# A change to a kernel

A Trainium2 kernel in raw Bass. Each change is traced through the code before it is run; then its result is given, and at the end why.

## The inputs

From the reference program:

~~~python
D_MODEL = 1024
BATCH = 1
SEQ = 256
DEPTH = 2
HEAD_DIM = 64
MLA_HEADS = 8
MLA_Q_RANK = 192
MLA_KV_RANK = 128
MLA_NOPE = 64
MLA_ROPE = 32
MLA_V = 64
ROPE_THETA = 10000.0
FOX_HEADS = 8
DSA_HEADS = 8
IDX_HEADS = 8
IDX_DIM = 32
DSA_MAX_TOPK = 256
N_BRANCH = 3
BRANCH_WIDTH = MLA_HEADS * MLA_V
D_FF = 2816
CONV_WIDTH = 3
Q_BLOCK = 128
LN_EPS = 1e-5
RMS_EPS = 1e-6
DEEPNORM_ALPHA = (2 * DEPTH) ** 0.25
DEEPNORM_BETA = (8 * DEPTH) ** -0.25
SPLIT_SIZES = (
    MLA_Q_RANK, MLA_KV_RANK, MLA_ROPE,
    FOX_HEADS * HEAD_DIM, FOX_HEADS * HEAD_DIM, FOX_HEADS * HEAD_DIM, FOX_HEADS,
    DSA_HEADS * HEAD_DIM, HEAD_DIM, HEAD_DIM,
    IDX_HEADS * IDX_DIM, IDX_DIM, IDX_HEADS,
    N_BRANCH * D_MODEL,
)
D_IN = sum(SPLIT_SIZES)
kernel_name = 'hybrid_mla_fox_dsa_deepnorm'
_drawn_inputs = setup_inputs
def setup_inputs(seed: int = 0) -> dict:
    key = jax.random.key(seed)
    ks = jax.random.split(key, 20)
    f32 = jnp.float32
    nrm = lambda k, shape, scale: jax.random.normal(k, shape, f32) * scale
    x = nrm(ks[0], (BATCH, SEQ, D_MODEL), 1.0)
    start = jax.random.randint(ks[1], (BATCH, 1), 0, 1024, dtype=jnp.int32)
    positions = start + jnp.arange(SEQ, dtype=jnp.int32)[None, :]
    w_in = nrm(ks[2], (DEPTH, D_MODEL, D_IN), D_MODEL ** -0.5)
    b_gate = nrm(ks[3], (DEPTH, N_BRANCH, D_MODEL), 0.02)
    b_forget = 1.0 + 3.0 * jax.random.uniform(ks[4], (DEPTH, FOX_HEADS), f32)
    mla_q_norm = 1.0 + nrm(ks[5], (DEPTH, MLA_Q_RANK), 0.02)
    mla_kv_norm = 1.0 + nrm(ks[6], (DEPTH, MLA_KV_RANK), 0.02)
    mla_w_uq = nrm(ks[7], (DEPTH, MLA_Q_RANK, MLA_HEADS * (MLA_NOPE + MLA_ROPE)), MLA_Q_RANK ** -0.5)
    mla_w_ukv = nrm(ks[8], (DEPTH, MLA_KV_RANK, MLA_HEADS * (MLA_NOPE + MLA_V)), MLA_KV_RANK ** -0.5)
    w_branch = nrm(ks[9], (DEPTH, N_BRANCH, BRANCH_WIDTH, D_MODEL), DEEPNORM_BETA * BRANCH_WIDTH ** -0.5)
    w_out = nrm(ks[10], (DEPTH, D_MODEL, D_MODEL), DEEPNORM_BETA * D_MODEL ** -0.5)
    ln1_g = 1.0 + nrm(ks[11], (DEPTH, D_MODEL), 0.02)
    ln1_b = nrm(ks[12], (DEPTH, D_MODEL), 0.02)
    ffn_w_up = nrm(ks[13], (DEPTH, D_MODEL, 2 * D_FF), D_MODEL ** -0.5)
    ffn_conv_w = nrm(ks[14], (DEPTH, CONV_WIDTH, D_FF), CONV_WIDTH ** -0.5)
    ffn_conv_b = nrm(ks[15], (DEPTH, D_FF), 0.02)
    ffn_w_down = nrm(ks[16], (DEPTH, D_FF, D_MODEL), DEEPNORM_BETA * D_FF ** -0.5)
    ln2_g = 1.0 + nrm(ks[17], (DEPTH, D_MODEL), 0.02)
    ln2_b = nrm(ks[18], (DEPTH, D_MODEL), 0.02)
    return {'x': x, 'positions': positions, 'w_in': w_in, 'b_gate': b_gate, 'b_forget': b_forget,
            'mla_q_norm': mla_q_norm, 'mla_kv_norm': mla_kv_norm, 'mla_w_uq': mla_w_uq, 'mla_w_ukv': mla_w_ukv,
            'w_branch': w_branch, 'w_out': w_out, 'ln1_g': ln1_g, 'ln1_b': ln1_b,
            'ffn_w_up': ffn_w_up, 'ffn_conv_w': ffn_conv_w, 'ffn_conv_b': ffn_conv_b, 'ffn_w_down': ffn_w_down,
            'ln2_g': ln2_g, 'ln2_b': ln2_b}
def setup_inputs(seed=0):
    import zlib
    import numpy as np
    out = dict(_drawn_inputs(seed))
    spreads = {}
    factors = {'b_gate': 8.0, 'mla_q_norm': 8.0, 'mla_kv_norm': 8.0, 'ffn_conv_b': 8.0}
    for name, (base, spread) in spreads.items():
        noise = np.random.default_rng([zlib.crc32(name.encode()), seed]).standard_normal(out[name].shape)
        drawn = base * np.exp(spread * noise) if base else spread * noise
        out[name] = __import__('jax').numpy.asarray(drawn.astype(out[name].dtype))
    for name, factor in factors.items():
        out[name] = (out[name] * factor).astype(out[name].dtype)
    return out
~~~

## The kernel

This version passes the check below. Parts that the changes do not touch are left out, as marked.

~~~python
from contextlib import ExitStack
import numpy as np
import concourse.bass as bass
from concourse import mybir
F32 = mybir.dt.float32
F32R = mybir.dt.float32r
BF16 = mybir.dt.bfloat16
I32 = mybir.dt.int32
ACT = mybir.ActivationFunctionType
ALU = mybir.AluOpType
AX = mybir.AxisListType
P = 128
T = 256
NT = T // P
DM = 1024
KD = DM // P
H = 8
NB = 3
HD = 64
ROPE = 32
HALF = ROPE // 2
QK = HD + ROPE
QR = 192
KVR = 128
IH, IDIM = 8, 32
# ... lines 26 to 28 left out
DEPTH = 2
# ... lines 30 to 35 left out
TOK_COLS = [(C_CQ, QR + KVR + ROPE), (C_SV, HD), (C_FL, H), (C_IW, IH)]
Z_CQ, Z_CKV, Z_KR = 0, QR, QR + KVR
Z_SV, Z_FL, Z_IW = QR + KVR + ROPE, QR + KVR + ROPE + HD, QR + KVR + ROPE + HD + H
ZW = Z_IW + IH
PANEL = 2048
A_AT, FV_AT, FQ_AT, UQ_AT, FK_AT, KEYS_AT, IQ_AT, UKV_AT, SQ_AT = 0, 2, 4, 6, 7, 9, 10, 11, 12
GATE_AT = 14
BR_AT = GATE_AT + NB * KD // 2
OUT_AT = BR_AT + 2 * NB
UP_AT = OUT_AT + 4
DOWN_AT = UP_AT + FT
DOWN_K = [4, 3, 3, 3, 3, 3, 3]
NP = DOWN_AT + 2 * len(DOWN_K)
NGATED = 4
NHI, NLO = 4, 6
# ... lines 51 to 56 left out
SLOTS = NB * H
# ... lines 58 to 64 stand in the diff
B_TOK = ((0, 1), (2, 3))
# ... lines 66 to 68 left out
B_KV = ((0, 1), (2, 3))
B_CUM = 4
B_BIAS = (4, 5)
B_INDEX = (0, 1, 2, 3)
# ... lines 73 to 79 stand in the diff
FEATURE_NO = {p: sum(n for q, n in FEATURES if q < p) for p, _ in FEATURES}
# ... lines 81 to 87 stand in the diff
    feature_product=7, features_by_act=10, features_by_dve=5,
    latent_squares=1, latent_rms=1, latents_normed=1, latents_turned=1, latents_scaled=1, latents_hi=1, latents_lo=1,
    mla_q_product=1, mla_q_ready=NT, rotations_ready=1, queries_rotated=1, rotated=1, mla_kv_product=3,
# ... lines 91 to 99 stand in the diff
    merged_lo_ready=KD,
# ... lines 101 to 103 left out
def build_program(nc, x, positions, w_in, b_gate, b_forget, q_norm, kv_norm, w_uq, w_ukv, w_branch, w_out,
                  ln1_g, ln1_b, w_up, conv_w, conv_b, w_down, ln2_g, ln2_b, out):
    ctx = ExitStack()
    with ctx:
        def sb(name, shape, dt=F32):
            return ctx.enter_context(nc.sbuf_tensor(name, shape, dt))
        def sem(name):
            return ctx.enter_context(nc.semaphore(name))
# ... lines 112 to 117 stand in the diff
        s_x_hi_ready = sem("x_hi_ready")
        s_x_lo_ready = sem("x_lo_ready")
        s_vectors_turned = sem("vectors_turned")
        s_vectors_ready = sem("vectors_ready")
# ... lines 122 to 149 left out
        s_decay_spread = sem("decay_spread")
# ... lines 151 to 157 stand in the diff
        s_gate_ready = sem("gate_ready")
        s_head_turned = sem("head_turned")
        s_head_ready = sem("head_ready")
# ... lines 161 to 166 stand in the diff
        s_turned_odd_ready = sem("turned_odd_ready")
# ... lines 168 to 185 left out
        s_hidden_hi_ready = sem("hidden_hi_ready")
# ... lines 187 to 193 stand in the diff
        s_const = ctx.enter_context(nc.semaphore("constants_ready"))
        s_setup = ctx.enter_context(nc.semaphore("setup_steps"))
# ... lines 196 to 201 stand in the diff
            return l > 0 and p in EARLY
        def turn_of(l, p):
            return l * NP + p - sum((m, q) < (l, p) for m in range(1, DEPTH) for q in EARLY)
        def slot_of(l, p, n):
            return n + p - A_AT if is_early(l, p) else turn_of(l, p) % n
# ... lines 207 to 212 left out
        ps = ctx.enter_context(nc.psum_tensor("ps", [P, 8, 512], F32))
# ... lines 214 to 217 left out
        x_tok = sb("x_tok", [P, NT, DM])
        xt_hi = sb("xt_hi", [P, KD, T], F32R)
        xt_lo = sb("xt_lo", [P, KD, T], F32R)
        ident = sb("ident", [P, P])
# ... lines 222 to 224 left out
        dist = sb("dist", [P, NT, T])
        cos = sb("cos_t", [P, NT, HALF])
        sin = sb("sin_t", [P, NT, HALF])
        ang = sb("ang", [P, NT, HALF])
        angc = sb("angc", [P, NT, HALF])
        vecs = sb("vecs", [P, P])
        vec_t = sb("vec_t", [P, P])
        bg2 = sb("bg2", [P, NB * KD])
        bfor = sb("bfor", [P, H])
        eps = sb("eps", [P, 2])
        with ExitStack() as over:
# ... lines 236 to 243 stand in the diff
        V_END = V_KN + 1
        def sized(stack):
            return lambda name, shape, dt=F32: stack.enter_context(nc.sbuf_tensor(name, shape, dt))
        with ExitStack() as att:
            sa = sized(att)
            z1 = sa("z1", [P, NT, ZW])
            gates_early = sa("gates_early", [P, SLOTS // 2, T])
            with ExitStack() as over:
                so = sized(over)
                rel_first = so("rel_first", [P, 4, T])
# ... lines 254 to 305 left out
        with ExitStack() as ffn:
# ... lines 307 to 320 left out
            scratch = sf("scratch", [P, 4])
            with ExitStack() as over:
                early_raw = over.enter_context(nc.sbuf_tensor("early_raw", [P, 2, 4 * ZW], F32))
            early_lo = sf("early_lo", [P, 2, 4 * ZW], F32R)
        with ExitStack() as start:
            ss = sized(start)
            pos_row = ss("pos_row", [P, T], I32)
            pos_col = ss("pos_col", [P, NT], I32)
            pos_f = ss("pos_f", [P, T])
            pos_c = ss("pos_c", [P, NT])
            freq = ss("freq", [P, HALF])
            turns = ss("turns", [P, NT, HALF])
        SPAN = (slice(0, P), slice(P, 3 * P))
        ROUND = 1.5 * 2 ** 23
        TWO_PI = (6.28125, 0.0019340515136718750, float(np.float32(2 * np.pi - 6.28125 - 0.0019340515136718750)))
        PI_BELOW = 3.1415925
# ... lines 337 to 339 left out
        def panel_raw(l, p):
            return early_raw[:, p - A_AT, :] if is_early(l, p) else raw[:, slot_of(l, p, NLO), :]
        def panel_lo(l, p):
            return early_lo[:, p - A_AT, :] if is_early(l, p) else w_lo[:, slot_of(l, p, NLO), :]
        def panel_hi(l, p):
            return early_hi[:, p - A_AT, :] if is_early(l, p) else w_hi[:, slot_of(l, p, NHI), :]
# ... lines 346 to 354 left out
        def even_slot_pair(s, lag):
            i, odd = divmod(s - lag, 2)
            return [i] if not odd and 0 <= i < PAIRS else []
# ... lines 358 to 363 left out
        def keys_values(c, t):
            src = ps[:, B_KV[c][t], :].rearrange("p (h n) -> p h n", n=2 * HD)
            k = k_tok[:, t, 4 * QK * c:4 * QK * (c + 1)].rearrange("p (h n) -> p h n", n=QK)
            v = v_tok[:, t, 4 * HD * c:4 * HD * (c + 1)].rearrange("p (h n) -> p h n", n=HD)
            return k[:, :, 0:HD], src[:, :, 0:HD], v, src[:, :, HD:2 * HD]
        def proj_psum(u):
            return ps[:, B_PROJ[u % len(B_PROJ)], 0:T]
# ... lines 371 to 380 stand in the diff
        def view(flat, k, ncol, k0=0, nk=None):
            nk = k - k0 if nk is None else nk
            return flat[:, 0:k * ncol].rearrange("p (k n) -> p k n", k=k)[:, k0:k0 + nk, :]
        def halves(l, p):
# ... lines 385 to 428 left out
            if p < DOWN_AT:
# ... lines 430 to 435 stand in the diff
                    for i in range(2)]
        def panel_extents(p):
# ... lines 438 to 445 left out
            if p >= DOWN_AT:
                return [(P, slice(0, 512 * DOWN_K[(p - DOWN_AT) % len(DOWN_K)]))]
            return [(P, slice(0, PANEL))]
# ... lines 449 to 469 stand in the diff
        def _(pe):
            def product(dst, a_hi, a_lo, b_hi, b_lo, first, last):
                pe.matmul(dst, a_hi, b_hi, start=first, stop=False)
                pe.matmul(dst, a_hi, b_lo, start=False, stop=False)
                return pe.matmul(dst, a_lo, b_hi, start=False, stop=last)
            def panel(l, p, k, ncol):
                pe.wait_ge(s_weights_lo, at("weights_lo", l, p + 1))
                return view(panel_hi(l, p), k, ncol), view(panel_lo(l, p), k, ncol)
            def token_half(l, p, t, k_of, nk, ncol, lhs, dst, first, last):
                whi, wlo = view(panel_hi(l, p), nk, ncol), view(panel_lo(l, p), nk, ncol)
# ... lines 480 to 484 left out
            def by_token(l, p, k_of, nk, ncol, lhs, banks, first, last):
                pe.wait_ge(s_weights_lo, at("weights_lo", l, p + 1))
                for t in range(NT):
                    yield t, token_half(l, p, t, k_of, nk, ncol, lhs, ps[:, banks[t], 0:ncol], first, last)
            def one_token_first(l, panels, lhs, turn):
                for t in range(NT):
                    for n, (p, c, k_of, nk, first, last) in enumerate(panels):
# ... lines 492 to 498 left out
                        if t == 1:
                            ins.then_inc(s_panel_used, 1)
                        elif last:
                            ins.then_inc(s_residual_product, 1)
            def keep_clock_up(bank, n):
                for _ in range(n):
# ... lines 505 to 514 stand in the diff
                                           ident[:])
# ... lines 516 to 525 stand in the diff
            def token_panel_half(l, t, chunk, half):
                first, ncol = ((A_AT, ZW), (FV_AT, H * HD))[chunk]
                if t == 0:
                    pe.wait_ge(s_weights_lo, at("weights_lo", l, first + half + 1))
                pe.wait_ge(s_x_lo_ready, at("x_lo_ready", l, 2 * t + half + 1))
# ... lines 531 to 646 left out
            def head_operands(l, h):
                if h == 0:
                    pe.wait_ge(s_rotated, at("rotated", l, 1))
                    pe.wait_ge(s_queries_rotated, at("queries_rotated", l, 1))
                    pe.wait_ge(s_features_by_act, at("features_by_act", l, 10))
                else:
                    pe.wait_ge(s_head_ready, at("head_ready", l, h))
                for t in range(NT):
                    pe.transpose(ps[0:QK, B_QK, P * t:P * t + P], q_tok[:, t, QK * h:QK * h + QK], ident[:])
                    ins = pe.transpose(ps[0:QK, B_QK, T + P * t:T + P * t + P], k_tok[:, t, QK * h:QK * h + QK], ident[:])
                ins.then_inc(s_head_turned, 1)
# ... lines 658 to 748 left out
            def turn_up(l, f):
                pe.wait_ge(s_up_tokens_ready, at("up_tokens_ready", l, UP_BY_TOKEN + f + 1))
                for i in range(2):
                    for t in range(NT):
                        ins = pe.transpose(ps[:, B_UP[f % len(B_UP)], T * i + P * t:T * i + P * t + P],
                                           u_tok[:, t, f, P * i:P * i + P], ident[:])
                ins.then_inc(s_up_turned, 1)
# ... lines 756 to 774 stand in the diff
# ... lines 775 to 780 left out
                    pe.wait_ge(s_vectors_ready, at("vectors_ready", l, 1))
# ... lines 782 to 798 left out
# ... lines 799 to 806 stand in the diff
                        scores(l, i)
                    for i in even_slot_pair(s, LAG_T):
# ... lines 809 to 840 left out
        def _(act):
            def split_hi(l, p):
                if l == DEPTH:
                    return
                act.wait_ge(loaded[slot_of(l, p, NLO)], loaded_count(l, p))
                if used_before(l, p, NHI):
                    act.wait_ge(s_panel_used, used_before(l, p, NHI))
                for n, cols in panel_extents(p):
                    ins = act.activation(panel_hi(l, p)[0:n, cols], panel_raw(l, p)[0:n, cols], ACT.Copy)
                ins.then_inc(s_weights_hi, 1)
# ... lines 851 to 894 left out
            def head_out(l, h):
                act.wait_ge(s_head_turned, at("head_turned", l, h + 1))
                if h >= 2:
                    act.wait_ge(s_scores_ready, at("scores_ready", l, 4 + h // 2))
                act.activation(qks[0:QK, h % 2, :, :], ps[0:QK, B_QK, :].rearrange("p (a t) -> p a t", a=2),
                               ACT.Copy).then_inc(s_head_ready, 1)
# ... lines 901 to 940 left out
            def load_vectors(l):
# ... lines 942 to 950 left out
                ):
                    act.dma_start(dst, src).then_inc(s_vecs, 16)
            def load_norm(l, g, b):
# ... lines 954 to 982 stand in the diff
# ... lines 983 to 1017 left out
                    if p == FV_AT + 1:
                        act.wait_ge(s_forget_logits_ready, at("forget_logits_ready", l, 1))
                        act.activation(fe[:], fe[:], ACT.Exp)
                        act.drain()
                        act.activation(fl[:], fe[:], ACT.Ln, bias=1.0).then_inc(s_forget_logs_ready, 1)
                features_out(l, SQ_AT + 1)
# ... lines 1024 to 1031 stand in the diff
                        softmax_exp(l, i, 0)
# ... lines 1033 to 1045 stand in the diff
                split_hi(l, OUT_AT + 1)
# ... lines 1047 to 1097 left out
                if l < DEPTH - 1:
# ... lines 1099 to 1106 stand in the diff
                dve.wait_ge(s_weights_hi, at("weights_hi", l, p + 1))
                for n, cols in panel_extents(p):
                    ins = dve.tensor_tensor(panel_lo(l, p)[0:n, cols], panel_raw(l, p)[0:n, cols],
                                            panel_hi(l, p)[0:n, cols].bitcast(F32), ALU.subtract)
                ins.then_inc(s_weights_lo, 1)
            def x_lo(l, j, t, half):
                dve.wait_ge(s_x_hi_ready, at("x_hi_ready", l, 4 * j + 2 * t + half + 1))
                dst, src = x_half(t, half)
# ... lines 1115 to 1175 left out
            def rotate_keys(l):
# ... lines 1177 to 1180 left out
                dve.tensor_copy(kt[:, :, :, HD:QK],
                                kr[:, :, None, :].broadcast_to([P, NT, H, ROPE])).then_inc(s_rotated, 1)
            def forget_logits(l):
                dve.drain()
                dve.tensor_tensor(fx[:], z1[:, :, Z_FL:Z_FL + H], bfor[:, None, :].broadcast_to([P, NT, H]), ALU.add)
                dve.drain()
                dve.scalar_tensor_tensor(fe[:], fx[:], -1.0, fx[:], ALU.mult, ALU.min).then_inc(s_forget_logits_ready, 1)
# ... lines 1188 to 1210 stand in the diff
                dve.match_replace(ixw[:, SPAN[t]], top8[:], ixw[:, SPAN[t]], TAKEN)
            def selection(l):
                dve.drain()
                dve.tensor_scalar(selm[:], ixw[:], (LOWEST + TAKEN) / 2, MASKED, ALU.is_gt, ALU.mult)
                dve.drain()
                dve.tensor_tensor(selm[:], selm[:], mask3[:], ALU.add)
            def row_least(l, i):
                b, j = divmod(i, 4)
                dve.wait_ge(s_scores_ready, at("scores_ready", l, i + 1))
                if i >= 2:
# ... lines 1221 to 1228 stand in the diff
                        src, dst = ps[:, B_S[a], SPAN[t]], prob[:, i % 2, a, SPAN[t]]
                        if b == DSA:
                            dve.scalar_tensor_tensor(dst, dist[:, t, 0:P * (t + 1)], 2.0 ** -(8 * (h + 1) / H), src,
                                                     ALU.mult, ALU.add)
                    if b == DSA:
                        dve.drain()
                    for t in range(NT):
                        src, dst = ps[:, B_S[a], SPAN[t]], prob[:, i % 2, a, SPAN[t]]
                        if b == DSA:
                            src = dst
                        if b == FOX:
                            more = decay_first[:, h, :] if t == 0 else decay[:, h, :]
                        else:
                            more = (None, mask3, selm)[b][:, SPAN[t]]
# ... lines 1243 to 1256 stand in the diff
            def outputs_lo(l, i):
                dve.wait_ge(s_outputs_hi_ready, at("outputs_hi_ready", l, i + 1))
                hi, lo = outputs(i)
                dve.tensor_tensor(lo, ps[:, B_O, 0:T], hi.bitcast(F32),
                                  ALU.subtract).then_inc(s_outputs_lo_ready, 1)
            def merge(l, q, tiles=range(4)):
                n, c = divmod(q, 2)
                if q == 0 and 0 in tiles:
                    dve.wait_ge(s_gate_ready, at("gate_ready", l, SLOTS))
                for jj in tiles:
                    u, gate = KD * n + 4 * c + jj, KD * W_BRANCH[n] + 4 * c + jj
                    if jj == 3:
                        dve.wait_ge(s_panel_used, at("panel_used", l, BR_AT + q + 1))
                    else:
                        dve.wait_ge(s_proj_product, at("proj_product", l, 3 * q + jj + 1))
                    if u >= KD + NGATED:
                        dve.wait_ge(s_merged_added, at("merged_added", l, u - KD - NGATED + 1))
                    dst = merged[:, u, :] if n == 0 else gated[:, u % NGATED, :]
                    dve.scalar_tensor_tensor(dst, gate_at(gate), 1.0, proj_psum(u), ALU.add,
                                             ALU.mult).then_inc(s_proj_gated, 1)
# ... lines 1277 to 1319 left out
            def hidden(l, f, buf, first):
# ... lines 1321 to 1323 left out
                dve.tensor_tensor(hf[:, buf, :], ge[:, buf, :], ps[:, B_UP[f % len(B_UP)], T:2 * T], ALU.mult).then_inc(s_hidden_ready, 1)
            def hidden_lo(l, f, buf):
# ... lines 1326 to 1331 stand in the diff
            dve.drain()
# ... lines 1333 to 1373 stand in the diff
                    if p in (FK_AT, FK_AT + 1):
                        fox_keys(l, p)
                    if p == KEYS_AT:
# ... lines 1377 to 1383 stand in the diff
                    if p == 1:
# ... lines 1385 to 1402 left out
                        log_forget(l)
# ... lines 1404 to 1430 stand in the diff
                merged_lo(l, 1)
                split_lo(l, OUT_AT + 1)
# ... lines 1433 to 1484 left out
        def _(pool):
# ... lines 1486 to 1492 left out
            pool.tensor_copy(ident_b[:], ident[:]).then_inc(s_const, 1)
# ... lines 1494 to 1496 left out
                                         pattern=[[-1, P]], channel_multiplier=1)
# ... lines 1498 to 1518 stand in the diff
                        pool.wait_ge(s_merged_added, at("merged_added", l, u - 2 * KD + 1))
                    pool.tensor_tensor(merged[:, u % KD, :], merged[:, u % KD, :], gated[:, u % NGATED, :],
                                       ALU.add).then_inc(s_merged_added, 1)
# ... lines 1522 to 1533 left out
~~~

## The check

Each version is built for the chip and then run in the instruction-level simulator with its race detector on. The run must end, and the outputs must be finite and agree with the reference within bounds. A version can fail by a data race, a semaphore race, a deadlock, NaN or inf, wrong values, a read of memory that it has not written, or a refusal by the build. The simulator fills memory that was never written with NaN and refuses most reads of bytes that still belong to an earlier tile.

## Change 1, to the kernel above

~~~diff
--- before.py
+++ after.py
@@ -58,7 +58,7 @@
 PAIRS = SLOTS // 2
 FOX, MLA, DSA = 0, 1, 2
 W_BRANCH = (1, 0, 2)
-LAG_S, LAG_E, LAG_T, LAG_V = 2, 3, 4, 5
+LAG_S, LAG_E, LAG_T, LAG_V = 1, 2, 3, 4
 LAST_SLOT = 2 * (PAIRS - 1) + LAG_V
 HEAD_ROWS = (HD, QK, HD)
 B_S, B_PT, B_GATE, B_O, B_QK = (0, 1), (2, 3), (4, 5), 6, 7
@@ -73,7 +73,7 @@
 B_PROJ = (4, 5, 7)
 B_R = ((2, 3), (0, 1))
 B_X = ((4, 5), (6, 7))
-B_VEC = 3
+B_VEC = (4, 3)
 B_UP = (6, 7, 4, 5)
 B_UP_TOK = (2, 0, 4)
 FEATURES = ((FQ_AT, 2), (FQ_AT + 1, 2), (FK_AT, 2), (FK_AT + 1, 2), (KEYS_AT, 1), (IQ_AT, 2), (SQ_AT, 2), (SQ_AT + 1, 2))
@@ -81,7 +81,7 @@
 FEATURE_TILES = sum(n for _, n in FEATURES)
 BY_DVE = {FK_AT, FK_AT + 1, KEYS_AT}
 PER = dict(
-    weights_hi=NP, weights_lo=NP, panel_used=NP,
+    weights_hi=NP, weights_lo=NP, panel_used=NP, first_hi=1, first_lo=1,
     x_ready_0=4, x_ready_1=4, x_turned=4 * NT, x_hi_ready=4 * NT, x_lo_ready=4 * NT,
     vectors_turned=1, vectors_ready=1, gate_bias_ready=1,
     tokens_product=2, tokens_even_ready=2, tokens_odd_ready=2,
@@ -91,9 +91,9 @@
     mla_kv_even_ready=2, mla_kv_odd_ready=2,
     forget_logits_ready=1, forget_logs_ready=1, log_forgets_ready=1, decay_product=1, decay_ready=1,
     decay_turned=4, decay_spread=4, decay_masked=1,
-    index_product=NT, index_relu_ready=NT, index_head_added=NT, index_masked=NT, selection_ready=1,
+    index_product=NT, index_relu_ready=NT, index_masked=NT, selection_ready=1,
     gate_product=SLOTS // 2, gate_ready=SLOTS, head_turned=H, head_ready=H,
-    scores_ready=PAIRS, maxima_ready=SLOTS, probs_ready=SLOTS, probs_normed=SLOTS,
+    scores_ready=PAIRS, maxima_ready=SLOTS, probs_ready=SLOTS, sums_inverted=PAIRS, probs_normed=SLOTS,
     probs_turned=SLOTS, turned_even_ready=PAIRS, turned_odd_ready=PAIRS,
     pair_output=PAIRS, outputs_hi_ready=PAIRS, outputs_lo_ready=PAIRS,
     proj_product=NB * KD * 3 // 4, proj_gated=NB * KD, merged_added=(NB - 1) * KD, merged_hi_ready=KD,
@@ -112,6 +112,8 @@
         s_weights_hi = sem("weights_hi")
         s_weights_lo = sem("weights_lo")
         s_panel_used = sem("panel_used")
+        s_first_hi = sem("first_hi")
+        s_first_lo = sem("first_lo")
         s_x_ready_0 = sem("x_ready_0")
         s_x_ready_1 = sem("x_ready_1")
         s_x_turned = sem("x_turned")
@@ -151,7 +153,6 @@
         s_decay_masked = sem("decay_masked")
         s_index_product = sem("index_product")
         s_index_relu_ready = sem("index_relu_ready")
-        s_index_head_added = sem("index_head_added")
         s_index_masked = sem("index_masked")
         s_selection_ready = sem("selection_ready")
         s_gate_product = sem("gate_product")
@@ -161,6 +162,7 @@
         s_scores_ready = sem("scores_ready")
         s_maxima_ready = sem("maxima_ready")
         s_probs_ready = sem("probs_ready")
+        s_sums_inverted = sem("sums_inverted")
         s_probs_normed = sem("probs_normed")
         s_probs_turned = sem("probs_turned")
         s_turned_even_ready = sem("turned_even_ready")
@@ -187,7 +189,8 @@
         s_hidden_lo_ready = sem("hidden_lo_ready")
         loaded = [ctx.enter_context(nc.semaphore(f"w_loaded{i}")) for i in range(NLO + len(EARLY))]
         s_in = ctx.enter_context(nc.semaphore("inputs_loaded"))
-        s_x_in = [ctx.enter_context(nc.semaphore(f"x_loaded{t}")) for t in range(NT)]
+        s_first_in = ctx.enter_context(nc.semaphore("first_half_loaded"))
+        s_x_in = [ctx.enter_context(nc.semaphore(f"x_loaded{t}")) for t in range(NT + 1)]
         s_vecs = ctx.enter_context(nc.semaphore("vectors_loaded"))
         s_gb = ctx.enter_context(nc.semaphore("norm_vectors_loaded"))
         s_keys_copied = ctx.enter_context(nc.semaphore("keys_copied"))
@@ -196,6 +199,8 @@
         s_out = ctx.enter_context(nc.semaphore("outputs_stored"))
         def at(name, l, count):
             return l * PER[name] + count
+        def normed(l, j, half):
+            return 4 * l + 2 * j + half - 1
         def later(l, p, n):
             return divmod(l * NP + p + n, NP)
         def is_early(l, p):
@@ -236,8 +241,6 @@
             early_hi = over.enter_context(nc.sbuf_tensor("early_hi", [P, 2, PANEL], F32R))
         ot_hi = sb("ot_hi", [P, 8, T], F32R)
         ot_lo = sb("ot_lo", [P, 8, T], F32R)
-        waited = sb("waited", [P, NT + 1])
-        taken = sb("taken", [P, NT + PAIRS])
         V_CW, V_CB, V_BG = 0, 3 * FT, 4 * FT
         V_QN = V_BG + NB * KD
         V_KN = V_QN + 2
@@ -371,10 +374,12 @@
         def feature_psum(p, i):
             return ps[:, B_FEAT[(FEATURE_NO[p] + i) % 2], 0:T]
         inv_freq = (np.float32(THETA) ** (-np.arange(HALF, dtype=np.float32) / np.float32(HALF))).astype(np.float32)
-        def loads(p):
-            return 2 if p != KEYS_AT and p not in (A_AT, A_AT + 1) else 3 if p == KEYS_AT else 2 + len(TOK_COLS) - 1
+        def loads(l, p):
+            if p in (A_AT, A_AT + 1):
+                return len(TOK_COLS) + (1 if (l, p) != (0, 0) else 0)
+            return 3 if p == KEYS_AT else 2
         def loaded_count(l, p):
-            return 16 * sum(loads(g % NP) for g in range(l * NP + p + 1)
+            return 16 * sum(loads(*divmod(g, NP)) for g in range(l * NP + p + 1)
                             if slot_of(*divmod(g, NP), NLO) == slot_of(l, p, NLO))
         def weight_rows(w, l, r0, nr, c0, ncol):
             return w[bass.ds(l, 1), r0:r0 + nr, c0:c0 + ncol].rearrange("a (k p) n -> p (a k) n", p=P)
@@ -430,6 +435,13 @@
                 return up_halves(l, s, p - UP_AT)
             c, g = divmod(p - DOWN_AT, len(DOWN_K))
             return cut(w_down, P * sum(DOWN_K[:g]), DOWN_K[g], 512 * c, 512)
+        def first_panel(half):
+            panel, rows, to = view(panel_raw(0, A_AT), 4, ZW), 256 * half, 0
+            pieces = []
+            for c, n in TOK_COLS:
+                pieces.append((panel[:, 2 * half:2 * half + 2, to:to + n], weight_rows(w_in, 0, rows, 256, c, n)))
+                to += n
+            return pieces
         def up_halves(l, s, f):
             return [(view(s, KD, 2 * P)[:, :, P * i:P * i + P],
                      w_up[bass.ds(l, 1), :, bass.ds(f * P + DFF * i, P)].rearrange("a (k p) n -> p (a k) n", p=P))
@@ -449,21 +461,27 @@
         block = ctx.enter_context(nc.Block())
         @block.sync
         def _(sp):
-            for t in range(NT):
-                sp.dma_start(x_tok[:, t, :], x[0, P * t:P * t + P, :]).then_inc(s_x_in[t], 16)
+            for half in range(2):
+                cols = slice(512 * half, 512 * half + 512)
+                sp.dma_start(x_tok[:, 0, cols], x[0, 0:P, cols]).then_inc(s_x_in[half], 16)
+            for dst, src in first_panel(0)[:2]:
+                sp.dma_start(dst, src).then_inc(s_first_in, 16)
+            for dst, src in first_panel(1):
+                sp.dma_start(dst, src).then_inc(loaded[slot_of(0, 0, NLO)], 16)
+            sp.dma_start(x_tok[:, 1, :], x[0, P:2 * P, :]).then_inc(s_x_in[2], 16)
             for l in range(DEPTH):
                 for p in range(NP):
                     if used_before(l, p, NLO):
                         sp.wait_ge(s_panel_used, used_before(l, p, NLO))
-                    for dst, src in halves(l, p):
+                    for dst, src in halves(l, p) if (l, p) != (0, 0) else []:
                         sp.dma_start(dst, src).then_inc(loaded[slot_of(l, p, NLO)], 16)
             for t in range(NT):
                 for half in range(2):
                     cols = slice(512 * half, 512 * half + 512)
                     if t == 0:
-                        sp.wait_ge(s_x_ready_0, DEPTH * PER["x_ready_0"] + half + 1)
+                        sp.wait_ge(s_x_ready_0, normed(DEPTH, 0, half))
                     else:
-                        sp.wait_ge(s_x_ready_1, DEPTH * PER["x_ready_1"] + half + 1)
+                        sp.wait_ge(s_x_ready_1, normed(DEPTH, 0, half))
                     sp.dma_start(out[0, P * t:P * t + P, cols], x_tok[:, t, cols]).then_inc(s_out, 16)
             sp.wait_ge(s_out, 16 * 2 * NT)
         @block.tensor
@@ -505,10 +523,12 @@
                     pe.matmul(ps[:, bank, 0:P], ident_b[:], ident_b[:], start=True, stop=True)
             def turn_x(l, j, t):
                 for half in range(2):
-                    if t == 0:
-                        pe.wait_ge(s_x_ready_0, at("x_ready_0", l, 2 * j + half + 1))
+                    if l == 0 and j == 0:
+                        pe.wait_ge(s_x_in[2 * t if t else half], 16)
+                    elif t == 0:
+                        pe.wait_ge(s_x_ready_0, normed(l, j, half))
                     else:
-                        pe.wait_ge(s_x_ready_1, at("x_ready_1", l, 2 * j + half + 1))
+                        pe.wait_ge(s_x_ready_1, normed(l, j, half))
                     for k in range(KD // 2):
                         kk = KD // 2 * half + k
                         ins = pe.transpose(ps[:, B_X[t][half], P * k:P * k + P], x_tok[:, t, P * kk:P * kk + P],
@@ -516,10 +536,27 @@
                     ins.then_inc(s_x_turned, 1)
             def turn_vectors(l):
                 pe.wait_ge(s_vecs, 16 * N_VECS * (l + 1))
-                pe.transpose(ps[:, B_VEC, 0:P], vecs[:], ident[:]).then_inc(s_vectors_turned, 1)
+                pe.transpose(ps[:, B_VEC[l], 0:P], vecs[:], ident[:]).then_inc(s_vectors_turned, 1)
+            def first_token_panel():
+                whi, wlo = view(panel_hi(0, A_AT), 4, ZW), view(panel_lo(0, A_AT), 4, ZW)
+                for t in range(NT):
+                    if t == 1:
+                        turn_x(0, 0, 1)
+                    pe.wait_ge(s_x_lo_ready, 2 * t + 1)
+                    for k in range(4):
+                        if t == 0 and k == 0:
+                            pe.wait_ge(s_first_lo, 1)
+                        if t == 0 and k == 2:
+                            pe.wait_ge(s_weights_lo, 1)
+                        tok = slice(P * t, P * t + P)
+                        ins = product(ps[:, B_TOK[0][t], 0:ZW], xt_hi[:, k, tok], xt_lo[:, k, tok], whi[:, k, :], wlo[:, k, :],
+                                      k == 0, False)
+                ins.then_inc(s_panel_used, 1)
             def token_panel(l, chunk, half):
-                at, ncol = ((A_AT, ZW), (FV_AT, H * HD))[chunk]
-                for t, ins in by_token(l, at + half, 4 * half, 4, ncol, (xt_hi, xt_lo), B_TOK[chunk], half == 0, half == 1):
+                if chunk == 0:
+                    pe.wait_ge(s_x_lo_ready, at("x_lo_ready", l, 4))
+                first, ncol = ((A_AT, ZW), (FV_AT, H * HD))[chunk]
+                for t, ins in by_token(l, first + half, 4 * half, 4, ncol, (xt_hi, xt_lo), B_TOK[chunk], half == 0, half == 1):
                     if half == 1 and t == 0:
                         ins.then_inc(s_tokens_product, 1)
                 ins.then_inc(s_panel_used, 1)
@@ -756,19 +793,15 @@
             pe.wait_ge(s_const, N_CONST)
             for l in range(DEPTH):
                 if l == 0:
-                    before = {0: 48, 1: 24}
-                    for t in range(NT):
-                        keep_clock_up(B_X[1][1], before[t])
-                        turn_x(l, 0, t)
-                    keep_clock_up(2, 8)
-                    pe.wait_ge(s_x_lo_ready, at("x_lo_ready", l, 3))
-                    token_panel(l, 0, 0)
+                    keep_clock_up(B_X[1][1], 20)
+                    turn_x(l, 0, 0)
+                    keep_clock_up(B_X[1][1], 24)
+                    first_token_panel()
+                    token_panel(l, 0, 1)
+                    token_panel(l, 1, 0)
                     turn_vectors(l)
-                    pe.wait_ge(s_x_lo_ready, at("x_lo_ready", l, 4))
-                    token_panel(l, 0, 1)
+                    token_panel(l, 1, 1)
                     pe.wait_ge(s_vectors_ready, at("vectors_ready", l, 1))
-                    token_panel(l, 1, 0)
-                    token_panel(l, 1, 1)
                 else:
                     token_panel_half(l, 0, 0, 0)
                     turn_vectors(l)
@@ -799,8 +832,8 @@
                 for s in range(LAST_SLOT + 1):
                     if s < SLOTS:
                         gate_tile(l, s)
-                    if H <= s < 2 * H:
-                        head_operands(l, s - H)
+                    if H - 1 <= s < 2 * H - 1:
+                        head_operands(l, s - H + 1)
                     if SLOTS <= s:
                         branch_panel(l, s - SLOTS, (0, 1))
                     for i in even_slot_pair(s, LAG_S):
@@ -954,29 +987,36 @@
                 one = bass.ds(l, 1)
                 act.dma_start(ln_g[:], g[one].rearrange("a d -> (a d)").partition_broadcast(P)).then_inc(s_gb, 16)
                 act.dma_start(ln_b[:], b[one].rearrange("a d -> (a d)").partition_broadcast(P)).then_inc(s_gb, 16)
+            for dst, src in first_panel(0)[2:]:
+                act.dma_start(dst, src).then_inc(s_first_in, 16)
             act.dma_start(pos_row[:], positions.partition_broadcast(P)).then_inc(s_in, 16)
             act.dma_start(pos_col[:], positions.rearrange("a (t p) -> p (a t)", p=P),
                           allow_slow_non_contiguous=True).then_inc(s_in, 16)
             act.wait_ge(s_setup, 1)
-            act.wait_ge(s_x_in[0], 16)
-            for i in range(2):
-                act.activation(scratch[:, i:i + 1], eps[:, 0:1], ACT.Copy).then_inc(s_x_ready_0, 1)
-            act.wait_ge(s_x_in[1], 16)
-            for i in range(2, 4):
-                act.activation(scratch[:, i:i + 1], eps[:, 0:1], ACT.Copy).then_inc(s_x_ready_1, 1)
+            act.activation(scratch[:, 0:1], eps[:, 0:1], ACT.Copy)
             for l in range(DEPTH):
                 if l == 0:
                     x_hi(l, 0, 0)
-                    split_hi(l, 0)
+                    for half in range(2):
+                        cols = slice(2 * ZW * half, 2 * ZW * half + 2 * ZW)
+                        if half == 0:
+                            act.wait_ge(s_first_in, 16 * len(TOK_COLS))
+                        else:
+                            act.wait_ge(loaded[slot_of(0, 0, NLO)], loaded_count(0, 0))
+                        ins = act.activation(panel_hi(0, 0)[:, cols], panel_raw(0, 0)[:, cols], ACT.Copy)
+                        if half == 0:
+                            ins.then_inc(s_first_hi, 1)
+                        else:
+                            ins.then_inc(s_weights_hi, 1)
                     x_hi(l, 0, 1)
+                    split_hi(l, 1)
                     load_vectors(l)
-                    split_hi(l, 1)
                 for p in range(GATE_AT):
                     if l == 0 or p >= 2:
                         split_hi(*later(l, p, 2))
-                    if p == 0:
+                    if p == (FV_AT if l == 0 else 0):
                         act.wait_ge(s_vectors_turned, at("vectors_turned", l, 1))
-                        act.activation(vec_t[:], ps[:, B_VEC, 0:P], ACT.Copy).then_inc(s_vectors_ready, 1)
+                        act.activation(vec_t[:], ps[:, B_VEC[l], 0:P], ACT.Copy).then_inc(s_vectors_ready, 1)
                     if p in (A_AT + 1, FV_AT + 1):
                         tokens_out(l, p // 2)
                     if p in (FQ_AT, FQ_AT + 1, IQ_AT, SQ_AT):
@@ -1024,8 +1064,6 @@
                 index_relu(l, 1)
                 act.wait_ge(s_gate_bias_ready, at("gate_bias_ready", l, 1))
                 for s in range(LAST_SLOT + 1):
-                    if s % 2 == 0 and s < SLOTS:
-                        split_hi(l, GATE_AT + s // 2 + 2)
                     for i in even_slot_pair(s, LAG_T + 1):
                         probs_odd_out(l, i)
                     for i in even_slot_pair(s, LAG_E):
@@ -1033,13 +1071,16 @@
                         softmax_exp(l, i, 1)
                     for i in even_slot_pair(s, LAG_V + 1):
                         outputs_hi(l, i)
+                    if s % 2 == 1 and s < SLOTS:
+                        split_hi(l, GATE_AT + s // 2 + 2)
                     if s < SLOTS:
                         gate(l, s)
-                    if H <= s < 2 * H:
-                        head_out(l, s - H)
+                    if H - 1 <= s < 2 * H - 1:
+                        head_out(l, s - H + 1)
                     if SLOTS <= s:
                         split_hi(l, BR_AT + s - SLOTS + 2)
                 outputs_hi(l, PAIRS - 1)
+                split_hi(l, BR_AT + 5)
                 split_hi(l, OUT_AT)
                 merged_hi(l, 0)
                 merged_hi(l, 1)
@@ -1099,8 +1140,6 @@
                     x_hi(l + 1, 0, 1)
         @block.vector
         def _(dve):
-            def take_wait(n):
-                dve.memset(taken[:, n:n + 1], 0.0)
             def split_lo(l, p):
                 if l == DEPTH:
                     return
@@ -1188,23 +1227,10 @@
             def log_forget(l):
                 dve.wait_ge(s_forget_logs_ready, at("forget_logs_ready", l, 1))
                 dve.scalar_tensor_tensor(fx[:], fx[:], 0.0, fl[:], ALU.min, ALU.subtract).then_inc(s_log_forgets_ready, 1)
-            def index_scores(l, t):
-                dve.wait_ge(s_index_relu_ready, at("index_relu_ready", l, t + 1))
-                rel, keys = (rel_first, rel_second)[t], P * (t + 1)
-                for h in range(IH):
-                    w = z1[:, t, Z_IW + h:Z_IW + h + 1]
-                    r = rel[:, h % 4, keys * (h // 4):keys * (h // 4) + keys]
-                    if h == 0:
-                        ins = dve.tensor_scalar(ix[:, SPAN[t]], r, w, None, ALU.mult)
-                    else:
-                        dve.drain()
-                        ins = dve.scalar_tensor_tensor(ix[:, SPAN[t]], r, w, ix[:, SPAN[t]], ALU.mult, ALU.add)
-                ins.then_inc(s_index_head_added, 1)
             def take_eight(l, n):
                 t = n // (TOPK // 8)
                 if n % (TOPK // 8) == 0:
                     dve.wait_ge(s_index_masked, at("index_masked", l, t + 1))
-                    take_wait(t)
                 dve.drain()
                 dve.max(top8[:], ixw[:, SPAN[t]])
                 dve.drain()
@@ -1221,8 +1247,6 @@
                     dve.wait_ge(s_probs_turned, at("probs_turned", l, 2 * i - 2))
                 if i == 0:
                     dve.wait_ge(s_decay_masked, at("decay_masked", l, 1))
-                if b != DSA:
-                    take_wait(NT + i)
                 for a in range(2):
                     h = 2 * j + a
                     for t in range(NT):
@@ -1243,14 +1267,9 @@
                         ins = dve.tensor_tensor_reduce(dst, src, more, 1.0, 3.0e38, ALU.add, ALU.min,
                                                        accum_out=least[:, i % 2, a, t:t + 1])
                     ins.then_inc(s_maxima_ready, 1)
-            def normalise(l, i, a):
-                dve.wait_ge(s_probs_ready, at("probs_ready", l, 2 * i + a + 1))
-                dve.reciprocal(rinv[:, i % 2, a, :], rsum[:, i % 2, a, :])
-                dve.drain()
-                for t in range(NT):
-                    p = prob[:, i % 2, a, SPAN[t]]
-                    ins = dve.tensor_scalar(p, p, rinv[:, i % 2, a, t:t + 1], None, ALU.mult)
-                ins.then_inc(s_probs_normed, 1)
+            def invert_sums(l, i):
+                dve.wait_ge(s_probs_ready, at("probs_ready", l, 2 * i + 2))
+                dve.reciprocal(rinv[:, i % 2, :, :], rsum[:, i % 2, :, :]).then_inc(s_sums_inverted, 1)
             def probs_even_out(l, i):
                 dve.wait_ge(s_probs_turned, at("probs_turned", l, 2 * i + 1))
                 dve.tensor_copy(pts[:, 0, :], ps[:, B_PT[0], 0:3 * P]).then_inc(s_turned_even_ready, 1)
@@ -1326,6 +1345,31 @@
                 dve.wait_ge(s_hidden_hi_ready, at("hidden_hi_ready", l, f + 1))
                 dve.tensor_tensor(tile_at(ht_lo, f), hf[:, buf, :], tile_at(ht_hi, f).bitcast(F32),
                                       ALU.subtract).then_inc(s_hidden_lo_ready, 1)
+            def positions_turned():
+                dve.wait_ge(s_in, 32)
+                dve.tensor_copy(pos_f[:], pos_row[:])
+                dve.tensor_copy(pos_c[:], pos_col[:])
+                dve.drain()
+                for t in range(NT):
+                    dve.tensor_scalar(dist[:, t, :], pos_f[:], pos_c[:, t:t + 1], None, ALU.subtract)
+                    dve.tensor_scalar(ang[:, t, :], freq[:], pos_c[:, t:t + 1], None, ALU.mult)
+                dve.drain()
+                dve.scalar_tensor_tensor(dist[:], dist[:], -1.0, dist[:], ALU.mult, ALU.max)
+                dve.tensor_scalar(turns[:], ang[:], 1.0 / (2 * np.pi), ROUND, ALU.mult, ALU.add)
+                dve.drain()
+                dve.tensor_scalar(turns[:], turns[:], -ROUND, None, ALU.add)
+                dve.drain()
+                for part in TWO_PI:
+                    dve.scalar_tensor_tensor(ang[:], turns[:], -part, ang[:], ALU.mult, ALU.add)
+                    dve.drain()
+                dve.tensor_scalar(angc[:], ang[:], np.pi / 2, None, ALU.add)
+                dve.drain()
+                dve.tensor_scalar(turns[:], angc[:], np.pi, -2 * np.pi, ALU.is_gt, ALU.mult)
+                dve.drain()
+                dve.tensor_tensor(angc[:], angc[:], turns[:], ALU.add)
+                dve.drain()
+                dve.tensor_scalar(ang[:], ang[:], PI_BELOW, -PI_BELOW, ALU.min, ALU.max)
+                dve.tensor_scalar(angc[:], angc[:], PI_BELOW, -PI_BELOW, ALU.min, ALU.max).then_inc(s_setup, 1)
             dve.memset(eps[:, 0:1], LN_EPS)
             dve.memset(eps[:, 1:2], RMS_EPS)
             dve.memset(vecs[:], 0.0)
@@ -1333,41 +1377,30 @@
             dve.memset(freq[:, 0:1], float(inv_freq[0])).then_inc(s_setup, 1)
             for j in range(1, HALF):
                 dve.memset(freq[:, j:j + 1], float(inv_freq[j]))
-            dve.wait_ge(s_in, 32)
-            dve.tensor_copy(pos_f[:], pos_row[:])
-            dve.tensor_copy(pos_c[:], pos_col[:])
-            dve.drain()
-            for t in range(NT):
-                dve.tensor_scalar(dist[:, t, :], pos_f[:], pos_c[:, t:t + 1], None, ALU.subtract)
-                dve.tensor_scalar(ang[:, t, :], freq[:], pos_c[:, t:t + 1], None, ALU.mult)
-            dve.drain()
-            dve.scalar_tensor_tensor(dist[:], dist[:], -1.0, dist[:], ALU.mult, ALU.max)
-            dve.tensor_scalar(turns[:], ang[:], 1.0 / (2 * np.pi), ROUND, ALU.mult, ALU.add)
-            dve.drain()
-            dve.tensor_scalar(turns[:], turns[:], -ROUND, None, ALU.add)
-            dve.drain()
-            for part in TWO_PI:
-                dve.scalar_tensor_tensor(ang[:], turns[:], -part, ang[:], ALU.mult, ALU.add)
-                dve.drain()
-            dve.tensor_scalar(angc[:], ang[:], np.pi / 2, None, ALU.add)
-            dve.drain()
-            dve.tensor_scalar(turns[:], angc[:], np.pi, -2 * np.pi, ALU.is_gt, ALU.mult)
-            dve.drain()
-            dve.tensor_tensor(angc[:], angc[:], turns[:], ALU.add)
-            dve.drain()
-            dve.tensor_scalar(ang[:], ang[:], PI_BELOW, -PI_BELOW, ALU.min, ALU.max)
-            dve.tensor_scalar(angc[:], angc[:], PI_BELOW, -PI_BELOW, ALU.min, ALU.max).then_inc(s_setup, 1)
             dve.wait_ge(s_const, N_CONST)
             for l in range(DEPTH):
                 if l == 0:
                     x_lo(l, 0, 0, 0)
                     x_lo(l, 0, 0, 1)
+                    for half in range(2):
+                        cols = slice(2 * ZW * half, 2 * ZW * half + 2 * ZW)
+                        if half == 0:
+                            dve.wait_ge(s_first_hi, 1)
+                        else:
+                            dve.wait_ge(s_weights_hi, 1)
+                        ins = dve.tensor_tensor(panel_lo(0, 0)[:, cols], panel_raw(0, 0)[:, cols],
+                                                panel_hi(0, 0)[:, cols].bitcast(F32), ALU.subtract)
+                        if half == 0:
+                            ins.then_inc(s_first_lo, 1)
+                        else:
+                            ins.then_inc(s_weights_lo, 1)
                     x_lo(l, 0, 1, 0)
-                    split_lo(l, 0)
                     x_lo(l, 0, 1, 1)
                     split_lo(l, 1)
+                    split_lo(l, 2)
+                    positions_turned()
                 for p in range(GATE_AT):
-                    if l == 0 or p >= 2:
+                    if p >= (1 if l == 0 else 2):
                         split_lo(*later(l, p, 2))
                     if p in (A_AT + 1, FV_AT + 1):
                         tokens_out(l, p // 2)
@@ -1377,7 +1410,7 @@
                         shared_keys(l)
                     if p == UQ_AT + 1:
                         rotate_queries(l)
-                    if p == 0:
+                    if p == FV_AT + 1:
                         dve.wait_ge(s_vectors_ready, at("vectors_ready", l, 1))
                         dve.tensor_scalar(bg2[:], vec_t[:, V_BG:V_BG + NB * KD], 0.5, None,
                                           ALU.mult).then_inc(s_gate_bias_ready, 1)
@@ -1404,27 +1437,26 @@
                     if p == FK_AT + 1:
                         rotate_keys(l)
                 for s in range(LAST_SLOT + 1):
-                    if s % 2 == 0 and s < SLOTS:
-                        split_lo(l, GATE_AT + s // 2 + 2)
-                    for i in even_slot_pair(s, LAG_E):
-                        row_least(l, i)
                     for i in even_slot_pair(s, LAG_T + 1):
                         probs_even_out(l, i)
                     for i in even_slot_pair(s, LAG_E):
-                        normalise(l, i, 0)
-                        normalise(l, i, 1)
+                        row_least(l, i)
+                    for i in even_slot_pair(s, LAG_E + 1):
+                        invert_sums(l, i)
                     for i in even_slot_pair(s, LAG_V + 1):
                         outputs_lo(l, i)
-                    if s < NT:
-                        index_scores(l, s)
+                    if SLOTS <= s:
+                        merge(l, s - SLOTS)
+                        split_lo(l, BR_AT + s - SLOTS + 2)
+                    if s % 2 == 1 and s < SLOTS:
+                        split_lo(l, GATE_AT + s // 2 + 2)
                     if 2 <= s < 18:
                         take_eight(l, s - 2)
-                    if s == 18:
+                    if s == 17:
                         selection(l)
-                    if SLOTS <= s:
-                        split_lo(l, BR_AT + s - SLOTS + 2)
-                        merge(l, s - SLOTS)
                 outputs_lo(l, PAIRS - 1)
+                merge(l, 3)
+                split_lo(l, BR_AT + 5)
                 split_lo(l, OUT_AT)
                 merge(l, 4)
                 merged_lo(l, 0)
@@ -1498,21 +1530,37 @@
             ins.then_inc(s_const, 1)
             pool.affine_select(out=tri[:, 0:P], in_=tri[:, 0:P], compare_op=ALU.is_ge, fill=0.0, base=0,
                                pattern=[[1, P]], channel_multiplier=-1).then_inc(s_const, 1)
-            def take_wait(n):
-                pool.tensor_tensor(waited[:, n:n + 1], eps[:, 0:1], eps[:, 0:1], ALU.mult)
             pool.wait_ge(s_const, N_CONST)
             pool.wait_ge(s_setup, 1)
             for l in range(DEPTH):
                 pool.wait_ge(s_decay_spread, at("decay_spread", l, 4))
-                take_wait(NT)
                 causal = dict(compare_op=ALU.is_ge, fill=MASKED, base=0, pattern=[[0, H], [-1, P]], channel_multiplier=1)
                 pool.affine_select(out=decay_first[:], in_=decay[:, :, 0:P], **causal)
                 pool.affine_select(out=decay[:, :, P:T], in_=decay[:, :, P:T], **causal).then_inc(s_decay_masked, 1)
                 for t in range(NT):
-                    pool.wait_ge(s_index_head_added, at("index_head_added", l, t + 1))
-                    take_wait(t)
+                    pool.wait_ge(s_index_relu_ready, at("index_relu_ready", l, t + 1))
+                    rel, keys = (rel_first, rel_second)[t], P * (t + 1)
+                    for h in range(IH):
+                        w = z1[:, t, Z_IW + h:Z_IW + h + 1]
+                        r = rel[:, h % 4, keys * (h // 4):keys * (h // 4) + keys]
+                        if h == 0:
+                            pool.tensor_scalar(ix[:, SPAN[t]], r, w, 1.0, ALU.mult, ALU.mult)
+                        else:
+                            pool.tensor_scalar(r, r, w, 1.0, ALU.mult, ALU.mult)
+                    for h in range(1, IH):
+                        r = rel[:, h % 4, keys * (h // 4):keys * (h // 4) + keys]
+                        pool.drain()
+                        pool.tensor_tensor(ix[:, SPAN[t]], ix[:, SPAN[t]], r, ALU.add)
+                    pool.drain()
                     pool.affine_select(out=ixw[:, SPAN[t]], in_=ix[:, SPAN[t]], compare_op=ALU.is_ge, fill=LOWEST,
                                        base=P * t, pattern=[[-1, P * (t + 1)]], channel_multiplier=1).then_inc(s_index_masked, 1)
+                for i in range(PAIRS):
+                    pool.wait_ge(s_sums_inverted, at("sums_inverted", l, i + 1))
+                    for a in range(2):
+                        for t in range(NT):
+                            p = prob[:, i % 2, a, SPAN[t]]
+                            ins = pool.tensor_scalar(p, p, rinv[:, i % 2, a, t:t + 1], 1.0, ALU.mult, ALU.mult)
+                        ins.then_inc(s_probs_normed, 1)
                 for u in range(KD, NB * KD):
                     pool.wait_ge(s_proj_gated, at("proj_gated", l, u + 1))
                     if u >= 2 * KD:
~~~

### Trace

1. Hunks in order.
- Lags become 1, 2, 3, 4, so `LAST_SLOT` = 22 + 4 = 26 (was 27). `B_VEC` becomes (4, 3).
- Semaphores `first_hi`, `first_lo`, `sums_inverted`, `first_half_loaded` and a third `x_loaded` arrive. `index_head_added` goes, and `normed` is added.
- `waited` and `taken` go. `loads` takes `l`; `first_panel` cuts panel 0 into two K halves.
- Sync: x tile 0 loads by column halves, with the first weights interleaved.
- PE: `turn_x` waits on the DMAs, `first_token_panel` is added, and the vectors turn later in layer 0. Heads start at slot 7.
- ACT: panel 0 is split in halves, the dummy increments of x_ready go, gate splits move to odd slots, and a tail `split_hi(l, BR_AT + 5)` is added.
- DVE: index scores and the normalising multiply leave, and `invert_sums` arrives. `positions_turned` moves from the start to after `split_lo(l, 2)`. The tail gains `merge(l, 3)`.
- Pool takes the index scores and the multiply.

2. Panel 0 loads. `TOK_COLS` has 4 entries. `s_first_in` receives two DMAs from SP and two from ACT, 64 in all; ACT waits for 16·4 = 64, so no partial value passes. The second half gives `loaded[0]` 64, and `loads(0,0)` = 4 + 0 gives 64. Panel 1 keeps 4 + 1 = 5, the old count. `halves` is skipped for (0,0) only. The halves cover columns 0:864 and 864:1728, and 1728 = 4·432. The counts agree.

3. Can PE read panel 0 early? k = 0, 1 wait for `s_first_lo` 1; k = 2, 3 wait for `s_weights_lo` 1. DVE increments each after the corresponding subtract. For t = 1, `turn_x(0,0,1)` comes first, then x_lo_ready ≥ 3. ACT does x_hi for tile 0, both halves of panel 0, then x_hi for tile 1; DVE follows in the same order. No cycle. `panel_used` rises once.

4. x_ready counts. The two initial increments per tile are gone. `normed(0,1,0)` = 1, `normed(1,0,0)` = 3, `normed(2,0,1)` = 8, matching four per layer less two. Layer 0, j = 0 waits on `s_x_in[0]`, `[1]`, `[2]`, each with one DMA of 16.

5. Bank 4 for vectors in layer 0. It held x tile 0 (`B_X[0]` = (4,5)), whose readers ended before x_lo_ready 2. The FV tokens use banks 2 and 3, so bank 3 would have held a live sum while bank 4 does not. ACT copies at p = 2, and PE waits for vectors_ready before the features. DVE waits for the vectors only at p = 3. PE's `turn_vectors` needs panel 2, whose lo part DVE makes before its loop. This closes.

6. Where do the position buffers lie? `with ExitStack() as start` opens after the `att` and `ffn` stacks close, so it begins at the same base as `att`. The first `att` tensor is `z1`, 2·432·4 = 3456 bytes per partition. In `start`, `pos_row` is 1024, `pos_col` 8, `pos_f` 1024, `pos_c` 8, `freq` 64 and `turns` 128: 2256 bytes even before any padding, inside or heavily overlapping `z1`. Token 0's row of `z1`, 1728 bytes, covers `pos_row` and most of `pos_f`.

7. Who writes `z1` first? ACT and DVE both call `tokens_out(l, p // 2)` at p = 1; `tokens_even_ready` and `tokens_odd_ready` suggest one token each. The body is not printed. The trigger is `s_tokens_product`, incremented by PE at t = 0 of `token_panel(l, 0, 1)`. That needs weights_lo 2 and x_lo_ready 4.

8. Is that after `positions_turned`? The old DVE computed the positions before its first `x_lo`, so any PE product that consumed x_lo was ordered behind them. The new DVE order is `x_lo` (1,1), `split_lo(l, 1)`, `split_lo(l, 2)`, `positions_turned()`. weights_lo reaches 2 at `split_lo(l, 1)`. PE can therefore finish the token product while DVE still waits for `s_in` 32 or reads `pos_row`, `pos_f`, `freq` and `turns`.

9. Does ACT have another wait? Its printed start waits for `s_setup` 1 only, which the `freq` memset gives; the second increment ends `positions_turned`. At p = 0 ACT does `split_hi` of panel 2, which needs only its load. At p = 1 it does `split_hi` of panel 3, then `tokens_out`. ACT lines 983 to 1017, where the sine must be taken, are left out. If it stands in the p = 0 trip behind `s_setup` 2, the overlap is ordered; if later, ACT's write to `z1` is unordered with DVE's reads and writes and with the `pos_row` DMA. No printed line closes it.

10. DVE's own part of `tokens_out` comes after `positions_turned` on its queue, with a `dve.drain()` behind the last reads and writes of the position buffers, so it is the ACT half that stays open.

11. Attention pipeline, i = 0: scores at slot 1, row_least 2, invert 3, turn 3, even and odd out 4, output 4, outputs_hi and outputs_lo 5. Middle, i = 4: scores at 9, with heads 0 and 1 at slots 7 and 8. Head 2 at slot 9 waits for scores_ready 5; PE issues scores(4) after turning head 2, so no cycle. Last, i = 11: scores 23, row_least 24, invert 25, output 26, with outputs_hi and outputs_lo after the loop.

12. Normalising on Pool. `invert_sums` waits for probs_ready 2i+2, and Pool waits for sums_inverted i+1. Reuse of `rinv` and `prob` for i goes through row_least's wait for probs_turned 2i−2, which implies Pool finished pair i−2. Operands are SBUF, legal for Pool.

13. Index scores on Pool. Products for h ≥ 1 write `r` in place, and each add follows `pool.drain()`. Masking has a drain before it and increments index_masked, which `take_eight` awaits. What overlays `rel_first` is left out. ACT's writes from slot 7 on follow softmax_exp(2), hence Pool's pair 0 and the index work; only tensors first written for pairs 0 and 1 could be exposed. Selection at slot 17 precedes row_least(8) at slot 18.

14. Gate and branch panels. Slot 1 splits GATE_AT+2, needed at slot 4; slot 23 splits BR_AT+1; slots 24 to 26 give BR_AT+2 to +4 and the tail gives +5. Merges are 0 to 2 in the loop, 3 in the tail. PE's loop now calls `branch_panel` for 0, 1, 2. The call for 3 would stand in lines 809 to 840, left out and unedited; a tail ranging from `LAST_SLOT` covers it, while a fixed start at 4 would hang `merge(l, 3)`. This cannot be settled.

15. Weighing. The counts, banks and pipeline close. The strongest printed finding is step 8: buffers under `z1` outlive the chain that used to order them, and ACT's tokens may land on them with no visible wait. It would be met in layer 0, well before the branch question of step 14. The forecast is a data race on the bytes shared by `z1` and the position buffers, held with moderate confidence because the sine's wait is unseen.

Verdict before the run: it fails with a data race (chance of passing: 42 in 100).

### Result

The version read memory that it had not written, or went out of bounds.

~~~text
RuntimeError: Attempt to read data for sbuf tensor pos_f (id: 92) accessed memory that's potentially conflicting with
  - z1 (line 249, 
~~~

## Trying a fix

Step 8 found it: `pos_f` (id 92) is read after `z1`, to whose entry line 249 belongs, took its bytes; the message is cut there. Repair: `positions_turned` must precede the increment of `s_weights_lo` to 2, which gates the token product, so that every write of `z1` follows.

~~~diff
--- before.py
+++ after.py
@@ -1397,7 +1397,7 @@
                     x_lo(l, 0, 1, 0)
                     x_lo(l, 0, 1, 1)
+                    positions_turned()
                     split_lo(l, 1)
                     split_lo(l, 2)
-                    positions_turned()
                 for p in range(GATE_AT):
                     if p >= (1 if l == 0 else 2):
~~~

PE's second token half waits for `s_weights_lo` 2, now raised after the position work, so neither writer of `z1` can come early. The position work needs only `s_in` 32, whose loads ACT issues first, so no cycle or count changes. The risks are hidden ones: `branch_panel` 3 may be missing from PE's tail, and tensors over `rel_first` may be written while Pool still reads it. Passing is somewhat more likely than not. Chance of passing: 68 in 100.

The patched version passed the check.

The pass confirms that `positions_turned()` ahead of `split_lo(l, 1)` cures the fault; the patched version was not run on a chip. It gives up the overlap of the position work with the second half of the first token product, since that half's weights now wait too. The position loads are not the very first that ACT issues, as the try put it: two loads of `first_panel(0)` stand ahead of them, but no wait does, so there is still no cycle. A wait for `s_setup` 2 before ACT's first `tokens_out` is another place to mend, untested here. The risks forecast for `branch_panel` 3 and `rel_first`, guessed from left-out lines, did not appear.

## Why change 1 failed

What decides is the order between the last read of a buffer and the first write of the tensor that shares its bytes; the rule is in the code's stacks and in the check. Before the change the position work stood ahead of the first `x_lo`, and no token product could finish without x_lo.

A chip could be harmed (not run): engines are ordered by semaphores alone, so distances could be read from token data, or `z1` overwritten by `pos_f`.

The trace in hindsight. Steps 6 to 9 reached the cause. What went wrong is the naming in step 15, "The forecast is a data race on the bytes shared by `z1` and the position buffers". It assumed that the race detector speaks first. The check also "refuses most reads of bytes that still belong to an earlier tile", and here two named tensors share bytes, so this read of the older one after a write of the other is refused under that rule. Step 8 already had the order of events that allows it.

Step 9 left open a sine behind `s_setup` 2 in the p = 0 trip; with ACT as the likely writer (the body of `tokens_out` is left out), the result speaks against such a wait ahead of the `z1` write. Step 14 kept alive a hang at `merge(l, 3)`; the patched version has the same loops and passes, so that fault is not there.

To carry over. When work is moved later past a semaphore increment that releases another engine, list its scratch buffers, find which later-phase tensor shares their bytes, and check that tensor's first write against the moved reads. If the two are separately named tensors over the same bytes, expect the stale-bytes refusal as well as a race.
